# A change to a kernel

A Trainium2 kernel in raw Bass. Each change is traced through the code before it is run; then its result is given, and at the end why.

## The inputs

From the reference program:

~~~python
D_MODEL = 1024
BATCH = 1
SEQ = 256
DEPTH = 1
DEC_BATCH = 8
DEC_SEQ = 8
PAST_LEN = 256
PAGE_SIZE = 128
PLE_DIM = 256
BRANCH_WIDTH = D_MODEL
A_WIDTH = BRANCH_WIDTH
A_GROUPS = 4
A_GROUP_WIDTH = A_WIDTH // A_GROUPS
CHUNK = 128
N_HEADS = 16
HEAD_DIM = BRANCH_WIDTH // N_HEADS
N_KV_HEADS = 4
HEADS_PER_KV = N_HEADS // N_KV_HEADS
CMP_LEN = 32
CMP_STRIDE = 16
CMP_HIDDEN = 256
SEL_LEN = 64
SEL_TOP = 16
SEL_QBLOCK = 64
WINDOW = 512
WIN_QBLOCK = 128
N_BUCKETS = 32
MAX_DISTANCE = 128
N_GROUPS = 4
EXPERTS_PER_GROUP = 8
N_EXPERTS = N_GROUPS * EXPERTS_PER_GROUP
TOP_K = 2
D_EXPERT = 512
MOE_BLOCK = 128
N_KV_SLOTS = 6
N_CACHE_SLOTS = 4
KV_COLS = N_KV_SLOTS * N_KV_HEADS * HEAD_DIM
NSA_GATE_COLS = 3 * N_HEADS
MERGE_GATE_COLS = 2 * D_MODEL
SPLIT_POINTS = (A_WIDTH, 2 * A_WIDTH, 2 * A_WIDTH + BRANCH_WIDTH,
                2 * A_WIDTH + BRANCH_WIDTH + KV_COLS,
                2 * A_WIDTH + BRANCH_WIDTH + KV_COLS + NSA_GATE_COLS)
EPS = 1e-6
NEG = -1e30
~~~

The reference program's inputs, by name, type and shape:

~~~text
x_prompt: float32 [1, 256, 1024]
x_sample: float32 [8, 8, 1024]
cache_kv: float32 [1, 21, 128, 4, 4, 64]
state_win_kv: float32 [1, 8, 256, 2, 4, 64]
page_table: int32 [8, 2]
p_prompt: float32 [1, 1, 256, 256]
p_sample: float32 [1, 8, 8, 256]
rel_bias: float32 [32, 16]
norm_mix: float32 [1, 1024]
w_in: float32 [1, 1024, 6704]
v_norm: float32 [1, 1024]
w_spatial: float32 [1, 4, 128, 128]
b_spatial: float32 [1, 4, 128]
pe_cmp: float32 [1, 2, 32, 64]
w_phi1: float32 [1, 2, 2048, 256]
w_phi2: float32 [1, 2, 256, 64]
w_branch: float32 [1, 2, 1024, 1024]
w_out: float32 [1, 1024, 1024]
norm_ffn: float32 [1, 1024]
w_router_group: float32 [1, 1024, 4]
b_router_group: float32 [1, 4]
w_router_expert: float32 [1, 1024, 32]
b_router_expert: float32 [1, 32]
w_exp_gate: float32 [1, 32, 1024, 512]
w_exp_up: float32 [1, 32, 1024, 512]
w_exp_down: float32 [1, 32, 512, 1024]
norm_ple: float32 [1, 1024]
w_ple_gate: float32 [1, 1024, 1024]
w_ple_proj: float32 [1, 256, 1024]
final_norm: float32 [1024]
~~~

## The kernel

This version passes the check below. Parts that the changes do not touch are left out, as marked.

~~~python
from contextlib import ExitStack
import numpy as np
import concourse.bass as bass
from concourse import mybir
F32 = mybir.dt.float32
I32 = mybir.dt.int32
U32 = mybir.dt.uint32
ALU = mybir.AluOpType
ACT = mybir.ActivationFunctionType
AX = mybir.AxisListType
D = 1024
KT = D // 128
# ... lines 13 to 23 left out
NE, EPG, NG, DE = 32, 8, 4, 512
# ... lines 25 to 29 left out
TILES = ((0, 128), (128, 128), (256, 64))
# ... lines 31 to 63 left out
def psum_plan():
# ... lines 65 to 75 left out
    before, jobs = jobs, []
# ... lines 77 to 111 left out
    def assign(some, banks):
        for n, (name, releases) in enumerate(some):
            bank = banks[n % len(banks)]
# ... lines 115 to 136 left out
def build(nc, x_prompt, x_sample, cache_kv, state_win_kv, page_table, p_prompt, p_sample, rel_bias,
# ... lines 138 to 147 left out
    with ExitStack() as ctx:
        def sb(name, shape, dt=F32):
            return ctx.enter_context(nc.sbuf_tensor(name, shape, dt))
        def sem(name):
            return ctx.enter_context(nc.semaphore(name))
        def scratch(name, shape, dt=F32):
            return nc.dram_tensor(name, shape, dt, kind="Internal").ap()
        ps = ctx.enter_context(nc.psum_tensor("ps", [128, 8, 512], F32))
# ... lines 156 to 166 left out
        stat = sb("stat", [128, 5, 4, 3])
# ... lines 168 to 203 left out
        xn2 = reg_x[:, 0:3072].rearrange("p (t n) -> p t n", t=3)
# ... lines 205 to 207 left out
        ye = [reg_x[:, a:a + 512] for a in (7168, 4096)]
        xg = reg_x[:, 3072:3584]
# ... lines 210 to 242 left out
        p_in = reg_pc[:, 0:768].rearrange("p (t n) -> p t n", t=3)
# ... lines 244 to 265 left out
        bank_full = [sem(f"bank_full{i}") for i in range(8)]
        bank_read = [sem(f"bank_read{i}") for i in range(8)]
        chunk_in = [sem(f"chunk_in{i}") for i in range(9)]
        x_in, diag_ready = [sem(f"x_in{i}") for i in range(3)], sem("diag_ready")
        rs_ready, h_ready = sem("rs_ready"), sem("h_ready")
        ident_in, cst_sem, rows_in, table_in = sem("ident_in"), sem("cst_in"), sem("rows_in"), sem("table_in")
        rel_row, small_w = sem("rel_row"), sem("small_w")
        br_in, w2_in, pg_in = sem("br_in"), sem("w2_in"), [sem(f"pg_in{i}") for i in range(2)]
        selw_ready, sel_turned, selT_ready, combined = sem("selw_ready"), sem("sel_turned"), sem("selT_ready"), sem("combined")
        x_main, cb_shifted = sem("x_main"), sem("cb_shifted")
        hist_in = [sem(f"hist_in{i}") for i in range(NB)]
        keys_in = [sem(f"keys_in{i}") for i in range(2)]
        values_in = [sem(f"values_in{i}") for i in range(2)]
        tab_out, bias_in, mask_in, gate_out, gate_in = sem("tab_out"), sem("bias_in"), sem("mask_in"), sem("gate_out"), sem("gate_in")
        kv_out, out_done = sem("kv_out"), sem("out_done")
        stat_init, sq_done, var_ready, rms_ready, rstd_ready = sem("stat_init"), sem("sq_done"), sem("var_ready"), sem("rms_ready"), sem("rstd_ready")
        xn_dve, xn_act, normed = sem("xn_dve"), sem("xn_act"), sem("normed")
        pe_row, h1_pad, b1_ready = sem("pe_row"), sem("h1_pad"), sem("b1_ready")
        qs_zero, csub, cexp, pc_ready = sem("qs_zero"), sem("csub"), sem("cexp"), sem("pc_ready")
        pp_in, x1_done, kcp_ready, wr_ready = sem("pp_in"), sem("x1_done"), sem("kcp_ready"), sem("wr_ready")
        normalised = sem("normalised")
# ... lines 287 to 293 stand in the diff
            sem("sel_ready"), sem("gathered"), sem("xe_ready"), sem("up_done"), sem("silu_done"), sem("sg_ready"),
            sem("turned"), sem("he_ready"),
# ... lines 296 to 302 stand in the diff
        gain_e_in = sem("gain_e_in")
        blank, blanked, row_put, row_in = sem("blank"), sem("blanked"), sem("row_put"), sem("row_in")
        block = ctx.enter_context(nc.Block())
        def filled(eng, job):
            bank, full, _, _ = plan[job]
            eng.wait_ge(bank_full[bank], full)
            return ps[:, bank, :]
        def release(ins, job):
            ins.then_inc(bank_read[plan[job][0]], 1)
        def evacuated(eng, job):
            bank, _, _, read = plan[job]
            eng.wait_ge(bank_read[bank], read)
# ... lines 315 to 330 left out
        def _(sp):
# ... lines 332 to 434 left out
            with sp.If(most > SLOTS):
                sp.wait_ge(down_done, NE)
                with sp.Fori(0, NE) as e:
                    sp.wait_ge(ov["down"], e * EXTRA + 1)
# ... lines 439 to 442 left out
                sp.wait_ge(ov["down"], NE * EXTRA + 1)
        @block.tensor
        def _(pe):
            def begin(job):
                bank, _, read, _ = plan[job]
                if read:
                    pe.wait_ge(bank_read[bank], read)
# ... lines 450 to 466 left out
            def turned_tile(t):
                t0, rows = TILES[t]
                for half in range(2):
                    pe.wait_ge(x2_done, 2 * t + half + 1)
                    out = begin(("hT3", t, half))
                    for k in range(4):
                        c0 = 512 * half + 128 * k
# ... lines 474 to 693 left out
            def gm_parts(first, count):
                for n in range(first, first + count):
# ... lines 696 to 700 left out
                    c0 = 512 * k + 128 * (m % 4)
# ... lines 702 to 705 left out
            def u_parts(first, count):
                for n in range(first, first + count):
# ... lines 708 to 712 left out
                    c0 = 512 * k + 128 * m
# ... lines 714 to 722 left out
            for i in range(19):
# ... lines 724 to 730 left out
                first = 16 + 2 * i if i < 14 else 44 + 2 * (i - 16)
                if fill:
                    v_part(first)
                if 2 <= i <= 17:
                    j, pair, hh, qt, w_ = unit(i - 2)
                    pe.wait_ge(p_ready, i - 1)
                    for n in range(qt + 1):
                        out = begin(("pt", i - 2, n))
                        for part in range(4):
                            c0 = 512 * n + 128 * part
# ... lines 741 to 744 left out
                if i >= 3:
# ... lines 746 to 750 left out
                    for s in range(2):
                        for kt in range(n_kt):
                            for a in range(2):
                                g, c0 = 2 * pair + a, 128 * ((2 * a + s) * n_kt + kt)
# ... lines 755 to 874 left out
            def turned_half(t, half):
# ... lines 876 to 878 left out
                for k in range(4):
                    c0 = 512 * half + 128 * k
                    last = pe.transpose(out[:, rows * k:rows * k + rows], x[0:rows, t, c0:c0 + 128], ident[0:rows, 0:rows])
                finish(last, ("hT2", t, half))
            def routed(t, half):
                t0, rows = TILES[t]
# ... lines 885 to 887 left out
                out = ps[:, plan[("router", t)][0], :]
# ... lines 889 to 924 left out
            pe.wait_ge(p_in_s, 32)
            for k in range(2):
                turned_p = begin(("ppT", k))
                for t, (t0, rows) in enumerate(TILES):
                    last = pe.transpose(turned_p[:, t0:t0 + rows], p_in[0:rows, t, 128 * k:128 * k + 128], ident[0:rows, 0:rows])
                finish(last, ("ppT", k))
            pe.wait_ge(assigned, 2)
            pe.matmul(out[:, 32:64], upper, chosen[:, 1, :], start=False, stop=False)
# ... lines 933 to 942 stand in the diff
                for m in range(4):
                    last = pe.transpose(ps[:, bank, 128 * m:128 * m + 128], xg[:, 128 * m:128 * m + 128], ident)
                last.then_inc(s_done, 1)
            def turn_sel(i, bank):
                pe.wait_ge(selw_ready, i + 1)
                for t, (t0, rows) in enumerate(TILES):
                    last = pe.transpose(ps[:, bank, t0:t0 + rows], selw[0:rows, t, :], ident[0:rows, 0:rows])
# ... lines 950 to 966 left out
            def down(w_down, hb, out, rows=(0, 1, 2, 3), sg_count=None):
# ... lines 968 to 972 left out
                        last = pe.matmul(out[64 * c:64 * c + 64, :], hb[:, m, :], w[:, m, 512 * c:512 * c + 512],
                                         start=(m == 0), stop=(m == 3))
                return last
            rank_bank = plan["rank"][0]
# ... lines 977 to 987 stand in the diff
                w_gate, w_up = EXPERT_SLOTS[p % 3][0:2]
                first, last_one = keep == -1, keep == 3
                if keep is not None and keep >= 2:
                    pe.wait_ge(selT_ready, keep - 1)
                pe.wait_ge(xe_ready, e + 1)
# ... lines 993 to 1005 stand in the diff
                else:
                    down(slots[w_down], he[1 - par], ps[:, 5 - par, :], (2, 3), e + 1).then_inc(down_done, 1)
                turn_once(ps[:, 6, :]).then_inc(turned, 1)
                if keep in (0, 1, 2):
                    turn_sel(keep, 2 + par)
            def before_down(i, p):
                e, turn_no = i * 6 + p - 1, i * 2 + (p - 1) // 3 + 1
                pe.wait_ge(he_ready, e + 1)
                pe.wait_ge(ye_ready, e + 1)
                slot = EXPERT_SLOTS[(p - 1) % 3][2]
                pe.wait_ge(chunk_in[slot], (turn_no + uses[slot]) * 16)
# ... lines 1017 to 1026 left out
            combine(0, ye[1]).then_inc(combined, 1)
            before_down(NE // 6, NE % 6)
            down(slots[EXPERT_SLOTS[(NE - 1) % 3][2]], he[1], ps[:, 5, :]).then_inc(down_done, 1)
            pe.wait_ge(ye_ready, NE + 1)
            combine(1, ye[0]).then_inc(combined, 1)
            def last_stage():
                pe.wait_ge(ye_ready, NE + 2)
                combine(2, ye[1])
# ... lines 1035 to 1047 left out
            with pe.Else():
                pe.sem_inc(ov["down"], 1)
                pe.wait_ge(ye_ready, NE + 2)
                with pe.Fori(0, NE) as e:
                    for blk in range(EXTRA):
# ... lines 1053 to 1058 stand in the diff
                            pe.wait_ge(ov["chunk1"], (e + 1) * 16)
                            pe.wait_ge(ov["chunk2"], (e + 1) * 16)
                        pe.wait_ge(ov["xe"], n)
                        gate_up(slots[1], slots[2], xe[0], ps[:, 4, :]).then_inc(ov["up"], 1)
                        pe.wait_ge(ov["sg"], n)
                        turn(ps[:, 6, :]).then_inc(ov["turned"], 1)
                        pe.wait_ge(ov["he"], n)
                        down(slots[7], he[0], ps[:, 5, :]).then_inc(ov["down"], 1)
                pe.wait_ge(ov["ye"], NE * EXTRA + 1)
                last_stage()
        @block.scalar
        def _(act):
            chain = [0]
            def link(ins):
                chain[0] += 1
                ins.then_inc(act_chain, 1)
                act.wait_ge(act_chain, chain[0])
# ... lines 1076 to 1080 left out
            def squares(n, src, junk, tile_ready=None):
                act.wait_ge(stat_init, 1)
                for t, (_, rows) in enumerate(TILES):
                    if tile_ready:
                        tile_ready(t)
                    act.activation(junk[0:rows, t, :], src[t][0:rows, :], ACT.Square,
                                   accum_out=stat[0:rows, n, 0, t:t + 1]).then_inc(sq_done, 1)
                act.wait_ge(var_ready, n + 1)
                act.activation(stat[:, n, 2, :], stat[:, n, 1, :], ACT.Sqrt).then_inc(rms_ready, 1)
            def load_sqrt(n):
                act.wait_ge(stat_init, 1)
                link(act.activation(stat[:, n, 2, :], stat[:, 4 if n == 0 else n, 0, :], ACT.Sqrt))
            load_sqrt(0)
            evacuated(act, "cols")
            for k in range(1, KT, 2):
                if k < 7:
                    t = k // 2
                    rows = TILES[t][1]
                    act.wait_ge(x_in[t], 16)
                    act.activation(xn[0:rows, t, :], x[0:rows, t, :], ACT.Square,
                                   accum_out=stat[0:rows, 0, 0, t:t + 1]).then_inc(sq_done, 1)
                src = filled(act, ("hT", k))
                release(act.activation(hT[:, k, :], src[:, 0:N], ACT.Copy, scale=cols[:, k:k + 1]), ("hT", k))
            act.wait_ge(var_ready, 1)
            act.activation(stat[:, 0, 2, :], stat[:, 0, 1, :], ACT.Sqrt).then_inc(rms_ready, 1)
            src = filled(act, ("kv", 0, 1))
            act.wait_ge(rs_ready, 1)
            release(act.activation(kvc[:, :, :, 1, :], src.rearrange("p (s g d) -> p s g d", s=2, g=G), ACT.Copy, scale=rtok[:, 1:2]), ("kv", 0, 1))
            for c in (1, 2):
                src = filled(act, ("kv", c, 1))
                release(act.activation(kvp[:, 1, c - 1, :], src, ACT.Copy, scale=stat[:, 0, 3, 1:2]), ("kv", c, 1))
# ... lines 1112 to 1145 left out
            def copy_v(n):
# ... lines 1147 to 1149 left out
                if t == 2:
                    for half in range(2):
                        c0 = 512 * c + 256 * half
# ... lines 1153 to 1215 left out
            for t, (_, rows) in enumerate(TILES):
# ... lines 1217 to 1227 left out
            def square_row_sums(t):
                rows = TILES[t][1]
                act.wait_ge(x1_done, 2 * (0, 2, 1)[t] + 2)
                act.activation(xn2[0:rows, t, :], x[0:rows, t, :], ACT.Square,
                               accum_out=stat[0:rows, 2, 0, t:t + 1]).then_inc(sq_done, 1)
            def copy_turned(t, half):
                t0, rows = TILES[t]
                src = filled(act, ("hT2", t, half))
                release(act.activation(hT[:, 4 * half:4 * half + 4, t0:t0 + rows],
                                       src[:, 0:4 * rows].rearrange("p (k n) -> p k n", k=4), ACT.Copy), ("hT2", t, half))
            def root(group, ts):
                act.wait_ge(var_ready, 3 + group)
                act.activation(stat[:, 2, 2, ts], stat[:, 2, 1, ts], ACT.Sqrt).then_inc(rms_ready, 1)
# ... lines 1241 to 1243 left out
            for c in range(2):
                src = filled(act, ("xo", c, 2))
                release(act.activation(xo_half[:, c, :], src[64:128, 0:256], ACT.Copy), ("xo", c, 2))
# ... lines 1247 to 1253 left out
            act.activation(xn2[:, 1, :].rearrange("p (c m q) -> p c m q", c=2, m=4), x[:, 1, :].rearrange("p (c q m) -> p c m q", c=2, m=4),
                           ACT.Copy, scale=stat[:, 2, 3, 1:2]).then_inc(xn_act, 1)
            for k in range(2):
                src = filled(act, ("ppT", k))
                release(act.activation(pT[:, k, :], src[:, 0:N], ACT.Copy), ("ppT", k))
# ... lines 1259 to 1263 left out
            act.activation(dl, dl, ACT.Exp).then_inc(dexp, 1)
            def activated(i, par, last_one=False):
                e = i * 2 + par
                act.wait_ge(up_done, e + 1)
                act.activation(sg.rearrange("p (m q) -> p q m", m=4), ps[0:64, 2 + par, :].rearrange("p (q m) -> p q m", m=4), ACT.Silu).then_inc(silu_done, 1)
                if not last_one:
                    act.wait_ge(gathered, e + 2)
                    act.activation(xg, ps[:, 1 - par, :], ACT.Copy).then_inc(xg_ready, 1)
            def result(i, par, first=False):
                act.wait_ge(down_done, i * 2 + par + 1)
                if not first:
                    act.wait_ge(ye_out[par], i * 16)
                act.activation(ye[par], ps[:, 4 + par, :], ACT.Copy).then_inc(ye_ready, 1)
            act.sem_inc(ye_ready, 2)
            act.wait_ge(gathered, 1)
            act.activation(xg, ps[:, 0, :], ACT.Copy).then_inc(xg_ready, 1)
            activated(0, 0)
            activated(0, 1)
            result(0, 0, True)
            activated(1, 0)
            result(0, 1, True)
            activated(1, 1)
            result(1, 0)
            with act.Fori(2, NE // 2 - 1) as i:
# ... lines 1288 to 1297 left out
            act.activation(ye[1], ps[:, 5, :], ACT.Copy).then_inc(ye_ready, 1)
            act.wait_ge(ranked, 1)
            most = act.value_load(route[:, :].bitcast(I32)[0:1, 1019:1020], min_val=0, max_val=N)
            with act.If(most > SLOTS):
                act.wait_ge(combined, 2)
                act.sem_inc(ov["ye"], 1)
                with act.Fori(0, NE) as e:
                    for blk in range(EXTRA):
                        n = e * EXTRA + blk + 1
                        act.wait_ge(ov["gathered"], n)
                        act.activation(xg, ps[:, 4, :], ACT.Copy).then_inc(ov["xg"], 1)
                        act.wait_ge(ov["up"], n)
                        act.activation(sg.rearrange("p (m q) -> p q m", m=4), ps[0:64, 4, :].rearrange("p (q m) -> p q m", m=4), ACT.Silu).then_inc(ov["silu"], 1)
                        act.wait_ge(ov["down"], n + 1)
                        act.wait_ge(ov["out"], n)
                        act.activation(ye[0], ps[:, 5, :], ACT.Copy).then_inc(ov["ye"], 1)
                act.wait_ge(ov["ye"], NE * EXTRA + 1)
            load_sqrt(3)
            act.wait_ge(up_done, NE)
            for t, (t0, rows) in enumerate(TILES):
                if t == 1:
                    src = filled(act, ("cb", 2))
                    release(act.activation(cb_half, src[64:128, :], ACT.Copy), ("cb", 2))
                    evacuated(act, ("cb", 2))
                    act.sem_inc(cb_shifted, 1)
                for c in range(2):
                    src = filled(act, ("pp", c, t))
                    release(act.activation(pp[0:rows, t, 512 * c:512 * c + 512], src[0:rows, :], ACT.Copy), ("pp", c, t))
                act.wait_ge(x2_done, 2 * t + 2)
                act.activation(xn2[0:rows, t, :], x[0:rows, t, :], ACT.Square,
                               accum_out=stat[0:rows, 3, 0, t:t + 1]).then_inc(sq_done, 1)
                src = filled(act, ("hT3", t, 1))
                for k in range(4):
                    ins = act.activation(hT[:, 4 + k, t0:t0 + rows], src[:, rows * k:rows * k + rows], ACT.Copy, scale=cols[:, 20 + k:21 + k])
                release(ins, ("hT3", t, 1))
            act.wait_ge(var_ready, 5)
            act.activation(stat[:, 3, 2, :], stat[:, 3, 1, :], ACT.Sqrt).then_inc(rms_ready, 1)
            act.wait_ge(rstd_ready, 6)
            for t in range(3):
                rows = TILES[t][1]
                rs = stat[0:rows, 3, 3, t:t + 1]
                for c in range(2):
                    src = filled(act, ("pg", c, t))
                    if t == 2:
                        for half in range(2):
                            c0 = 512 * c + 256 * half
                            release(act.activation(pgate[0:64, t, c0:c0 + 256], src[64 * half:64 * half + 64, 0:256], ACT.Sigmoid,
                                                   scale=stat[64 * half:64 * half + 64, 3, 3, 2:3]), ("pg", c, t))
# ... lines 1346 to 1348 left out
                act.activation(ysb[0:rows, t, :], x[0:rows, t, :], ACT.Square,
                               accum_out=stat[0:rows, 4, 0, t:t + 1]).then_inc(sq_done, 1)
                act.wait_ge(var_ready, 6 + t)
                act.activation(stat[:, 4, 2, t:t + 1], stat[:, 4, 1, t:t + 1], ACT.Sqrt).then_inc(rms_ready, 1)
        @block.vector
        def _(dve):
            chain = [0]
            def link(ins):
                chain[0] += 1
                ins.then_inc(dve_chain, 1)
                dve.wait_ge(dve_chain, chain[0])
            def rstd(n, squared=None, count=None, ts=slice(0, 3)):
                dve.wait_ge(sq_done, squared or 3 * (n + 1))
                dve.tensor_scalar(stat[:, n, 1, ts], stat[:, n, 0, ts], 1.0 / D, EPS, ALU.mult, ALU.add).then_inc(var_ready, 1)
                dve.wait_ge(rms_ready, count or n + 1)
                dve.reciprocal(stat[:, n, 3, ts], stat[:, n, 2, ts]).then_inc(rstd_ready, 1)
                dve.wait_ge(rstd_ready, count or n + 1)
            dve.memset(stat[:, :, 0, :], 1.0).then_inc(stat_init, 1)
# ... lines 1367 to 1375 left out
            for t, (_, rows) in enumerate(TILES):
                dve.tensor_scalar(diag[0:rows, t, :], ident[0:rows, :], stat[0:rows, 0, 3, t:t + 1], None, ALU.mult).then_inc(diag_ready, 1)
# ... lines 1378 to 1384 left out
            for c in range(3):
# ... lines 1386 to 1391 left out
                for half in range(2):
                    c0, part = 512 * c + 256 * half, slice(64 * half, 64 * half + 64)
# ... lines 1394 to 1423 left out
            for par in range(2):
                rows = slice(64 * par, 64 * par + 64)
                dve.tensor_copy(kcp[rows, :, par, 0:NC], kcT[rows, :, 0, :]).then_inc(kcp_ready, 1)
# ... lines 1427 to 1484 left out
            dve.tensor_tensor(bn, bn, bs[:, PAST:PAST + NQ].unsqueeze(1).broadcast_to([128, NB * NB, NQ]), ALU.add).then_inc(bsn_ready, 1)
# ... lines 1486 to 1536 left out
            for b in range(NB + 1):
# ... lines 1538 to 1550 left out
                if b < NB:
# ... lines 1552 to 1554 left out
                    release(dve.tensor_tensor(buf[:, :, 0:256].rearrange("p s (l t) -> p s l t", l=2),
                                              src.rearrange("p (s l t) -> p s l t", s=2, l=2), bias, ALU.add), ("ss", b))
                    src = filled(dve, ("sn", b))
                    release(dve.tensor_tensor(buf[:, :, 256:320], src[:, 0:128].rearrange("p (s t) -> p s t", s=2),
                                              bsn[:, b, :].unsqueeze(1).broadcast_to([128, 2, 64]), ALU.add), ("sn", b))
# ... lines 1560 to 1583 left out
            for t, (_, rows) in enumerate(TILES):
                dve.scalar_tensor_tensor(out=v[t][0:rows, :], in0=v[t][0:rows, :], scalar=stat[0:rows, 1, 3, t:t + 1],
                                         in1=gain_v[0:rows, :], op0=ALU.mult, op1=ALU.mult).then_inc(v_ready, 1)
            dve.wait_ge(bmix_ready, 2)
            for m in range(KT):
                src = filled(dve, ("mx", m))
                job = ("mx", m)
                ins = dve.tensor_tensor(mix_tmp, src[:, 0:N], bmix[:, m // 2, :], ALU.add)
                release(ins, job)
                bank, _, read, _ = plan[job]
                dve.wait_ge(bank_read[bank], read + 1)
# ... lines 1595 to 1601 left out
            for m in range(KT):
                src = filled(dve, ("br", 1, m))
                dve.wait_ge(gm_ready, 2)
                evacuated(dve, ("br", 0, m))
# ... lines 1606 to 1612 stand in the diff
            dve.wait_ge(br_in, 64)
            dve.tensor_tensor(wr[:, :, :], wr[:, :, :], cols[:, 8:16].unsqueeze(2).broadcast_to([128, KT, 40]), ALU.mult).then_inc(wr_ready, 1)
            def add_half(t, c):
                src = filled(dve, ("xo", c, t))
                if t < 2:
                    xs = x[:, t, 512 * c:512 * c + 512]
                    release(dve.tensor_tensor(xs, xs, src, ALU.add), ("xo", c, t))
# ... lines 1620 to 1623 left out
                release(dve.tensor_tensor(xs, xs, src[0:64, 0:256], ALU.add), ("xo", c, 2))
                evacuated(dve, ("xo", c, 2))
                xs = x[0:64, 2, 512 * c + 256:512 * c + 512]
                dve.tensor_tensor(xs, xs, xo_half[:, c, :], ALU.add).then_inc(x1_done, 1)
            def copy_turned(t, half):
                t0, rows = TILES[t]
# ... lines 1630 to 1642 left out
            rank_a = route[:, 920:1016].rearrange("p (e t) -> p e t", e=NE)
            rank12, w_more, dest_more = route[:, 108:114], route[:, 114:120], route[:, 120:126]
            mostf = route[:, 1018:1019]
            stored, w_main, we1, we = route[:, 0:6], route[:, 6:12], route[:, 12:15], route[:, 15:18]
# ... lines 1647 to 1650 left out
            def choose(tiles, ts):
                n = len(tiles)
                for t in tiles:
                    rows = TILES[t][1]
                    src = filled(dve, ("router", t))
                    release(dve.scalar_tensor_tensor(out=logits[0:rows, t, :], in0=src[0:rows, 0:40],
                                                     scalar=stat[0:rows, 2, 3, t:t + 1], in1=biasr[0:rows, :],
                                                     op0=ALU.mult, op1=ALU.add), ("router", t))
# ... lines 1659 to 1672 left out
                link(dve.tensor_reduce(se8[:, ts, :], prod[:, ts, :].rearrange("p t (g j) -> p t j g", g=4), AX.X, ALU.add))
# ... lines 1674 to 1678 left out
                link(dve.scalar_tensor_tensor(out=e12[:, :, ts], in0=gf[:, ts].unsqueeze(1).broadcast_to([128, 2, n]),
                                              scalar=float(EPG), in1=i12[:, :, ts], op0=ALU.mult, op1=ALU.add))
# ... lines 1681 to 1686 left out
                return dve.tensor_tensor(aa[:, ts, :], a12[:, 0, ts, :], a12[:, 1, ts, :], ALU.add)
            add_half(0, 0)
            add_half(0, 1)
            copy_turned(0, 0)
            add_half(2, 0)
# ... lines 1692 to 1702 stand in the diff
            add_half(1, 1)
            copy_turned(1, 1)
            rstd(2, 9, 4, slice(1, 2))
# ... lines 1706 to 1711 stand in the diff
                                         ALU.is_equal)
            def times_gain(out, bank=7):
                return dve.tensor_tensor(out.rearrange("p (c m) n -> p m c n", c=2),
# ... lines 1715 to 1720 stand in the diff
            release(dve.tensor_copy(ranks, src[:, 0:96].rearrange("p (t e) -> p t e", t=3)), "rank")
# ... lines 1722 to 1727 stand in the diff
                link(dve.tensor_tensor(tmp, a_, ranks, ALU.mult))
                link(dve.tensor_reduce(i1, tmp, AX.X, ALU.add))
                rk = rank12[:, 3 * k:3 * k + 3]
                link(dve.tensor_scalar(rk, i1, -1.0, None, ALU.add))
                link(dve.scalar_tensor_tensor(out=place[:, 3 * k:3 * k + 3], in0=rk, scalar=float(NE), in1=e_, op0=ALU.mult, op1=ALU.add))
            dve.tensor_copy(placei, place).then_inc(ranked, 1)
            dve.wait_ge(gexp, 1)
            link(dve.tensor_reduce(den, lg4, AX.X, ALU.add))
            link(dve.reciprocal(pg, den))
            dve.wait_ge(dexp, 1)
            link(dve.tensor_scalar(den, dl, 1.0, None, ALU.add))
# ... lines 1739 to 1741 left out
            for k, (e_, a_) in enumerate(((e1, a1), (e2, a2))):
                rk, wm, wk = rank12[:, 3 * k:3 * k + 3], w_more[:, 3 * k:3 * k + 3], (w1_, w2_)[k]
                link(dve.tensor_scalar(stored[:, 3 * k:3 * k + 3], e_, float(STORED), None, ALU.is_lt))
# ... lines 1745 to 1747 left out
                dve.tensor_tensor(w_main[:, 3 * k:3 * k + 3], wk, stored[:, 3 * k:3 * k + 3], ALU.mult)
                link(dve.tensor_scalar(i1, rk, -float(SLOTS), 0.0, ALU.add, ALU.max))
                link(dve.scalar_tensor_tensor(out=dest_more[:, 3 * k:3 * k + 3], in0=e_, scalar=float(MORE), in1=i1, op0=ALU.mult, op1=ALU.add))
            dve.tensor_copy(route[:, :].bitcast(U32)[:, 126:132], dest_more).then_inc(ranked, 1)
            dve.wait_ge(ranked, 3)
            def slot_rows():
                dve.wait_ge(row_in, 32)
                dve.tensor_scalar(slot_row[:, :].bitcast(U32), slot_row[:, :], cst[:, K_HALF:K_HALF + 1], None, ALU.add).then_inc(ranked, 1)
            def weigh_slots(n):
# ... lines 1757 to 1759 left out
                link(dve.tensor_tensor(we, we, we1, ALU.add))
                for t in range(3):
                    ins = dve.tensor_scalar(selw[:, t, :].rearrange("p (a n) -> p a n", a=2),
                                            iota[:, 0:SLOTS].unsqueeze(1).broadcast_to([128, 2, SLOTS]),
                                            rank_a[:, e, t:t + 1], we[:, t:t + 1], ALU.is_equal, ALU.mult)
                ins.then_inc(selw_ready, 1)
            def expert_steps(i, par, last_one=False, keep=None, first=False):
                e = i * 2 + par
                if keep is not None:
                    weigh_slots(keep)
                if not last_one and keep != 2:
                    dve.wait_ge(gathered, e + 1)
                    select(e + 2, sel[par], 0).then_inc(sel_ready, 1)
                dve.wait_ge(silu_done, e + 1)
                dve.wait_ge(up_done, e + 1)
# ... lines 1775 to 1780 stand in the diff
                dve.tensor_copy(he[par].rearrange("p m n -> p (m n)"), ps[:, 6, 0:256]).then_inc(he_ready, 1)
                if first:
                    slot_rows()
                if keep is not None:
                    dve.wait_ge(sel_turned, keep + 1)
                    dve.tensor_copy(selT[keep], ps[:, 2 + par, 0:N]).then_inc(selT_ready, 1)
            expert_steps(0, 0, first=True)
# ... lines 1788 to 1795 left out
            for t, (_, rows) in enumerate(TILES):
                dve.wait_ge(rows_back[t], 32)
                for k in range(2):
                    dve.scalar_tensor_tensor(out=x[0:rows, t, :], in0=gath[k][t][0:rows, :], scalar=w_main[0:rows, 3 * k + t:3 * k + t + 1],
                                             in1=x[0:rows, t, :], op0=ALU.mult, op1=ALU.add).then_inc(x_main, 1)
                    dve.wait_ge(x_main, 2 * t + k + 1)
            most = dve.value_load(route[:, :].bitcast(I32)[0:1, 1019:1020], min_val=0, max_val=N)
            with dve.If(most > SLOTS):
                dve.wait_ge(ye_ready, NE + 2)
                with dve.Fori(0, NE) as e:
# ... lines 1806 to 1811 stand in the diff
                        dve.tensor_tensor(sg.rearrange("p (m q) -> p m q", m=4), sg.rearrange("p (m q) -> p m q", m=4),
                                  ps[64:128, 4, :].rearrange("p (q m) -> p m q", m=4), ALU.mult).then_inc(ov["sg"], 1)
                        dve.wait_ge(ov["turned"], n)
                        dve.tensor_copy(he[0].rearrange("p m n -> p (m n)"), ps[:, 6, 0:256]).then_inc(ov["he"], 1)
                        dve.wait_ge(ov["down"], n + 1)
                dve.wait_ge(ov["rows"], 96)
                for t, (_, rows) in enumerate(TILES):
                    for k in range(2):
                        dve.scalar_tensor_tensor(out=x[0:rows, t, :], in0=gath[k][t][0:rows, :],
                                                 scalar=w_more[0:rows, 3 * k + t:3 * k + t + 1],
                                                 in1=x[0:rows, t, :], op0=ALU.mult, op1=ALU.add).then_inc(ov["added"], 1)
                        dve.wait_ge(ov["added"], 2 * t + k + 1)
            for t, (t0, rows) in enumerate(TILES):
                if t < 2:
                    for c in range(2):
                        xs = x[0:rows, t, 512 * c:512 * c + 512]
                        src = filled(dve, ("cb", t, c))
                        release(dve.tensor_tensor(xs, xs, src, ALU.add), ("cb", t, c))
                        evacuated(dve, ("cb", t, c))
                        dve.sem_inc(x2_done, 1)
                if t == 1:
                    xs = x[0:64, 2, 0:512]
                    src = filled(dve, ("cb", 2))
                    release(dve.tensor_tensor(xs, xs, src[0:64, :], ALU.add), ("cb", 2))
                    evacuated(dve, ("cb", 2))
                    dve.sem_inc(x2_done, 1)
                if t == 2:
                    dve.wait_ge(cb_shifted, 1)
                    xs = x[0:64, 2, 512:1024]
                    dve.tensor_tensor(xs, xs, cb_half, ALU.add).then_inc(x2_done, 1)
                    rstd(3, count=5)
                    dve.tensor_copy(stat[64:128, 3, 3, 2:3], stat[0:64, 3, 3, 2:3]).then_inc(rstd_ready, 1)
# ... lines 1844 to 1847 left out
            for t, (_, rows) in enumerate(TILES):
                for c in range(2):
# ... lines 1850 to 1854 left out
                    dve.tensor_tensor(xs, xs, part, ALU.add).then_inc(y_done, 1)
                dve.wait_ge(sq_done, 13 + t)
                dve.tensor_scalar(stat[:, 4, 1, t:t + 1], stat[:, 4, 0, t:t + 1], 1.0 / D, EPS, ALU.mult, ALU.add).then_inc(var_ready, 1)
                dve.wait_ge(rms_ready, 6 + t)
                link(dve.reciprocal(stat[:, 4, 3, t:t + 1], stat[:, 4, 2, t:t + 1]))
                dve.scalar_tensor_tensor(out=ysb[0:rows, t, :], in0=x[0:rows, t, :], scalar=stat[0:rows, 4, 3, t:t + 1],
                                         in1=gain_f[0:rows, :], op0=ALU.mult, op1=ALU.mult).then_inc(normalised, 1)
        @block.gpsimd
        def _(pool):
# ... lines 1864 to 1923 left out
            pool.dma_start(p_in[:, 0:2, :], p_prompt.rearrange("a b (t p) n -> p (a b t) n", p=128)).then_inc(p_in_s, 16)
            pool.dma_start(p_in[0:64, 2, :], p_sample.rearrange("a b t n -> (a b t) n")).then_inc(p_in_s, 16)
# ... lines 1926 to 1965 left out
            with pool.If(most > SLOTS):
                pool.sem_inc(ov["out"], 1)
                with pool.Fori(0, NE) as e:
                    for blk in range(EXTRA):
                        n = e * EXTRA + blk + 1
                        pool.wait_ge(ov["ye"], n + 1)
                        dst = more_rows[bass.ds(e, 1), SLOTS * blk:SLOTS * (blk + 1)].rearrange("a r n -> (a r) n")
                        pool.dma_start(halves(dst), ye[0]).then_inc(ov["stored"], 16)
                        pool.wait_ge(ov["stored"], n * 16)
# ... lines 1975 to 1977 left out
                pool.wait_ge(ov["added"], 6)
# ... lines 1979 to 2010 left out
~~~

## The check

Each version is built for the chip and then run in the instruction-level simulator with its race detector on. The run must end, and the outputs must be finite and agree with the reference within bounds. A version can fail by a data race, a semaphore race, a deadlock, NaN or inf, wrong values, a read of memory that it has not written, or a refusal by the build. The simulator fills memory that was never written with NaN and refuses most reads of bytes that still belong to an earlier tile.

## Change 1, to the kernel above

~~~diff
--- before.py
+++ after.py
@@ -287,7 +287,7 @@
         v_out, v_gelu, gm_ready = sem("v_out"), sem("v_gelu"), sem("gm_ready")
         neg_max, exp_done, p_ready, bsn_ready = sem("neg_max"), sem("exp_done"), sem("p_ready"), sem("bsn_ready")
         gain_v_in, ws_in_s, bmix_in, bmix_ready, v_ready = sem("gain_v_in"), sem("ws_in"), sem("bmix_in"), sem("bmix_ready"), sem("v_ready")
-        p_in_s, xn2_pad = sem("p_in"), sem("xn2_pad")
+        p_in_s, xg_added = sem("p_in"), sem("xg_added")
         gexp_in, gexp, dexp_in, dexp, assigned, ranked = sem("gexp_in"), sem("gexp"), sem("dexp_in"), sem("dexp"), sem("assigned"), sem("ranked")
         xg_ready, xg_turned = sem("xg_ready"), sem("xg_turned")
         sel_ready, gathered, xe_ready, up_done, silu_done, sg_ready, turned, he_ready, down_done, ye_ready, ye_out = (
@@ -296,7 +296,7 @@
             sem("down_done"), sem("ye_ready"),
             [sem(f"ye_out{i}") for i in range(2)])
         ov = {n: sem("more_" + n) for n in ("chunk0", "chunk1", "chunk2", "sel", "gathered", "xg", "xg_turned", "xe", "up", "silu", "sg", "turned", "he",
-                                            "down", "ye", "stored", "out", "rows", "added")}
+                                            "down", "ye", "added_rows", "stored", "out", "rows", "added")}
         rows_back = [sem(f"rows_back{i}") for i in range(3)]
         gain_f_in, x2_done, y_done = sem("gain_f_in"), sem("x2_done"), sem("y_done")
         act_chain, dve_chain, page_in = sem("act_chain"), sem("dve_chain"), sem("page_in")
@@ -933,10 +933,15 @@
             finish(pe.matmul(out[:, 96:128], ones, chosen[:, 1, :], start=False, stop=True), "rank")
             def gather(bufs, out, s_ready, count, s_done):
                 pe.wait_ge(s_ready, count)
-                for t in range(3):
+                for t in range(2):
                     for c in range(2):
-                        last = pe.matmul(out[64 * c:64 * c + 64, :], bufs[:, t, :], xn2[:, t, 512 * c:512 * c + 512],
-                                         start=(t == 0), stop=(t == 2))
+                        pe.matmul(out[64 * c:64 * c + 64, :], bufs[:, t, :], xn2[:, t, 512 * c:512 * c + 512],
+                                  start=(t == 0), stop=False)
+                for c in range(2):
+                    c0 = 512 * c
+                    pe.matmul(out[64 * c:64 * c + 64, 0:256], bufs[0:64, 2, :], xn2[0:64, 2, c0:c0 + 256], start=False, stop=True)
+                    last = pe.matmul(ps[64 * c:64 * c + 64, 6, 256:512], bufs[64:128, 2, :], xn2[64:128, 2, c0 + 256:c0 + 512],
+                                     start=True, stop=True)
                 last.then_inc(s_done, 1)
             def turn_rows(s_ready, count, s_done, bank=7):
                 pe.wait_ge(s_ready, count)
@@ -977,11 +982,11 @@
             for bank in range(8):
                 if bank != rank_bank:
                     pe.wait_ge(bank_read[bank], plan["expert loop"][bank])
-            pe.wait_ge(xn2_pad, 1)
-            pe.wait_ge(xn_dve, 2)
+            pe.wait_ge(xn_dve, 3)
             pe.wait_ge(xn_act, 1)
             gather(sel[0], ps[:, 0, :], sel_ready, 1, gathered)
             evacuated(pe, "rank")
+            pe.wait_ge(xg_added, 1)
             turn_rows(xg_ready, 1, xg_turned)
             def expert(i, p, keep=None):
                 e, par, turn_no = i * 6 + p, p % 2, i * 2 + p // 3 + 1
@@ -993,13 +998,15 @@
                 for slot in (w_gate, w_up):
                     pe.wait_ge(chunk_in[slot], (turn_no + uses[slot]) * 16)
                 gate_up(slots[w_gate], slots[w_up], xe[par], ps[:, 2 + par, :]).then_inc(up_done, 1)
+                if not first:
+                    before_down(i, p)
                 if not last_one:
                     gather(sel[1 - par], ps[:, 1 - par, :], sel_ready, e + 2, gathered)
                 if not first:
-                    before_down(i, p)
                     w_down = EXPERT_SLOTS[(p - 1) % 3][2]
                     down(slots[w_down], he[1 - par], ps[:, 5 - par, :], (0, 1))
                 if not last_one:
+                    pe.wait_ge(xg_added, e + 2)
                     turn_rows(xg_ready, e + 2, xg_turned)
                 if first:
                     pe.wait_ge(sg_ready, 1)
@@ -1053,6 +1060,7 @@
                         n = e * EXTRA + blk + 1
                         gather(sel[0], ps[:, 4, :], ov["sel"], n, ov["gathered"])
                         pe.wait_ge(ov["ye"], n)
+                        pe.wait_ge(ov["added_rows"], n)
                         turn_rows(ov["xg"], n, ov["xg_turned"], 5)
                         if blk == 0:
                             pe.wait_ge(ov["chunk0"], (e + 1) * 16)
@@ -1606,7 +1614,6 @@
                 release(dve.tensor_tensor(gmT[1][:, m, :], src[:, 0:N], gmT[1][:, m, :], ALU.mult), ("br", 1, m))
                 evacuated(dve, ("br", 1, m))
                 dve.tensor_tensor(mergedT[:, m, :], mergedT[:, m, :], gmT[1][:, m, :], ALU.add).then_inc(normed, 1)
-            dve.memset(xn2[64:128, 2, :], 0.0).then_inc(xn2_pad, 1)
             dve.memset(wr[:, :, 4:8], 0.0)
             dve.memset(biasr[:, 4:8], -3e38)
             link(dve.memset(route[:, 0:120], 0.0))
@@ -1692,11 +1699,13 @@
             add_half(2, 1)
             copy_turned(2, 0)
             rstd(2, 8, 3, slice(0, 3, 2))
-            for t in (0, 2):
-                rows = TILES[t][1]
-                dve.tensor_scalar(xn2[0:rows, t, :].rearrange("p (c m q) -> p c m q", c=2, m=4),
-                                  x[0:rows, t, :].rearrange("p (c q m) -> p c m q", c=2, m=4),
-                                  stat[0:rows, 2, 3, t:t + 1], None, ALU.mult).then_inc(xn_dve, 1)
+            dve.tensor_scalar(xn2[:, 0, :].rearrange("p (c m q) -> p c m q", c=2, m=4),
+                              x[:, 0, :].rearrange("p (c q m) -> p c m q", c=2, m=4),
+                              stat[:, 2, 3, 0:1], None, ALU.mult).then_inc(xn_dve, 1)
+            for r in range(2):
+                dve.tensor_scalar(xn2[64 * r:64 * r + 64, 2, :].rearrange("p (c m q) -> p c m q", c=2, m=4)[:, :, 2 * r:2 * r + 2, :],
+                                  x[0:64, 2, :].rearrange("p (c q m) -> p c m q", c=2, m=4)[:, :, 2 * r:2 * r + 2, :],
+                                  stat[0:64, 2, 3, 2:3], None, ALU.mult).then_inc(xn_dve, 1)
             add_half(1, 0)
             link(choose((0, 2), slice(0, 3, 2)))
             dve.tensor_tensor(route[:, 920:952], aa[:, 0, :], aa[:, 2, :], ALU.add).then_inc(assigned, 1)
@@ -1706,6 +1715,7 @@
             choose((1,), slice(1, 2)).then_inc(assigned, 1)
             src = filled(dve, "rank")
             link(dve.tensor_tensor(rank_a.rearrange("p e t -> p t e"), aa, src[:, 0:96].rearrange("p (t e) -> p t e", t=3), ALU.mult))
+            link(dve.tensor_copy(rank_a[64:128, :, 2], rank_a[0:64, :, 2]))
             def select(e, buf, first):
                 return dve.tensor_tensor(buf, iota[:, first:first + SLOTS].unsqueeze(1).broadcast_to([128, 3, SLOTS]),
                                          rank_a[:, bass.ds(e, 1), :].rearrange("p a t -> p (a t)").unsqueeze(2).broadcast_to([128, 3, SLOTS]),
@@ -1715,6 +1725,8 @@
                                          ps[:, bank, :].rearrange("p (m c n) -> p m c n", m=4, c=2),
                                          gain_e[:, :].rearrange("p (c m) -> p m c", c=2).unsqueeze(3).broadcast_to([128, 4, 2, SLOTS]),
                                          ALU.mult)
+            def add_rows():
+                return dve.tensor_tensor(xg[:, 256:512], xg[:, 256:512], ps[:, 6, 256:512], ALU.add)
             select(0, sel[0], 0).then_inc(sel_ready, 1)
             select(1, sel[1], 0).then_inc(sel_ready, 1)
             link(dve.tensor_reduce(mostf, src[:, 96:128], AX.X, ALU.max))
@@ -1722,6 +1734,8 @@
             dve.tensor_copy(route[:, :].bitcast(I32)[:, 1019:1020], mostf).then_inc(ranked, 1)
             evacuated(dve, "rank")
             dve.wait_ge(gain_e_in, 16)
+            dve.wait_ge(xg_ready, 1)
+            add_rows().then_inc(xg_added, 1)
             dve.wait_ge(xg_turned, 1)
             times_gain(xe[0]).then_inc(xe_ready, 1)
             for k, (e_, a_) in enumerate(((e1, a1), (e2, a2))):
@@ -1775,6 +1789,8 @@
                 dve.tensor_tensor(sg.rearrange("p (m q) -> p m q", m=4), sg.rearrange("p (m q) -> p m q", m=4),
                                   ps[64:128, 2 + par, :].rearrange("p (q m) -> p m q", m=4), ALU.mult).then_inc(sg_ready, 1)
                 if not last_one:
+                    dve.wait_ge(xg_ready, e + 2)
+                    add_rows().then_inc(xg_added, 1)
                     dve.wait_ge(xg_turned, e + 2)
                     times_gain(xe[1 - par]).then_inc(xe_ready, 1)
                 dve.wait_ge(turned, e + 1)
@@ -1806,6 +1822,8 @@
                     for blk in range(EXTRA):
                         n = e * EXTRA + blk + 1
                         select(e, sel[0], SLOTS * (blk + 1)).then_inc(ov["sel"], 1)
+                        dve.wait_ge(ov["xg"], n)
+                        add_rows().then_inc(ov["added_rows"], 1)
                         dve.wait_ge(ov["xg_turned"], n)
                         times_gain(xe[0], 5).then_inc(ov["xe"], 1)
                         dve.wait_ge(ov["silu"], n)
~~~

### Trace

1. The hunks in order.
- Semaphore `xn2_pad` is replaced by `xg_added`, and `ov["added_rows"]` is new.
- `gather`: tiles 0 and 1 are as before. Tile 2 is split into a matmul from partitions 0:64 into `out[64c:64c+64, 0:256]` and one from partitions 64:128 into `ps[64c:64c+64, 6, 256:512]`.
- PE start: the `xn2_pad` wait goes, `xn_dve` goes from 2 to 3, and a wait `xg_added >= 1` is added.
- `expert`: `before_down` moves ahead of `gather`, and a wait `xg_added >= e + 2` comes before `turn_rows`.
- PE overflow loop: wait `ov["added_rows"] >= n`.
- DVE: the memset of `xn2[64:128, 2, :]` is removed.
- DVE: `xn2` tile 2 is written in two pieces, r = 0, 1, at partitions 64r.
- DVE: `rank_a[0:64, :, 2]` is copied to `rank_a[64:128, :, 2]`.
- `add_rows`: `xg[:, 256:512] += ps[:, 6, 256:512]`, called at the start, in `expert_steps` and in the overflow loop.

2. Is unwritten `xn2` read once the memset is gone? With the `(c m q)` layout, q = 128, so m = 0, 1 are columns 512c to 512c+255 and m = 2, 3 are 512c+256 to 512c+511. Piece r = 0 writes partitions 0:64 at m 0:2, and r = 1 writes partitions 64:128 at m 2:4. The new matmuls read `xn2[0:64, 2, c0:c0 + 256]` and `xn2[64:128, 2, c0 + 256:c0 + 512]`, exactly those bytes. `xn_dve` now gets 1 + 2 = 3 increments, matching the wait of 3. The only wait tied to the memset, `xn2_pad`, is removed with it. Nothing unwritten is read here.

3. Are the values of the split right? `bufs[64:128, 2, :]` comes from `select`, which reads `rank_a`. The linked copy puts the tile-2 ranks on partitions 64:128 before the first `select`, so both halves pick the same tokens. Columns 0:256 of `out` get tiles 0, 1 and 2. Columns 256:512 get tiles 0 and 1, and `add_rows` adds the tile-2 part from bank 6 after ACT copies `out` into `xg`. The c = 0 and c = 1 `start=True` matmuls write different quadrants. The arithmetic is complete. `weigh_slots` also reads `rank_a[:, e, 2]`, but `turn_sel` transposes only `selw[0:rows, t, :]`, which is 0:64 for tile 2.

4. Are the operands legal? Each matmul has lhsT and rhs on the same start partition, 0 or 64, and its output starts at 0 or 64. In piece r = 1 the input and the scalar both start at partition 0. `add_rows` has one SBUF input and one PSUM input, in fp32. The passing code already moves data from 0:64 to 64:128 on DVE in the `stat[64:128, 3, 3, 2:3]` copy, which has the same form as the new `rank_a` copy. Columns 256:512 of `out` never see `stop=True`. The Trainium skill, "PSUM — Partial Sum Buffer", says the last-matmul flag has no observable effect on hardware. How the simulator treats such columns is not stated.

5. Can two row tiles write one bank at once inside `gather`? The same page warns that different row tiles may not write one bank together. The rows 0:64 matmul writes `out` (bank 0, 1 or 4) and the rows 64:128 matmul writes bank 6, so those two differ. The rows 0:64 matmul directly follows full 128-row matmuls into the same `out` bank. These share rows 0:64 of the array, so they are not disjoint row tiles.

6. Bank 6, PE write in `gather` against the DVE `he` copy out of `ps[:, 6, 0:256]`. In expert e, PE now runs `before_down(i, p)` first, where the local e is one lower, so it waits for `he_ready >= e`. That is the copy from DVE step e-1, and it covers `turn_once` of expert e-1.
- e = 0: no earlier copy exists. The first `gather` is behind `bank_read[bank]` for every bank but the rank bank. The bank number of "rank" is left out.
- e = 1: waits for `he_ready >= 1`.
- e = 30: waits for `he_ready >= 30`.
- e = 31: no gather.

The moved wait closes this.

7. Bank 6, PE write against the previous `add_rows` read. The gather in expert e follows PE's own wait `xg_added >= e + 1`, made in expert e-1, or the new wait of 1 for e = 0. That increment sits on the `add_rows` that read the previous gather, so the order holds. `turn_once(ps[:, 6, :])` in expert e comes after `pe.wait_ge(xg_added, e + 2)`, so it cannot overlap the read either. For e = 31 the last `add_rows`, count 32, was waited for in expert 30. The read in `add_rows` follows `xg_ready >= e + 2`, which ACT raises after `gathered >= e + 2`. That increment is attached to the last bank-6 matmul, and matmuls complete in program order on TensorE.

8. `xg` in SBUF. ACT writes it after `gathered >= e + 2`. That gather comes after PE waited `xg_added >= e + 1` and `xe_ready >= e + 1`, and the latter follows `xg_turned >= e + 1`. So both the earlier add and the earlier transposes are complete. `add_rows` follows `xg_ready`, and `turn_rows` follows `xg_added`. The chain is whole.

9. Does the earlier `before_down` close a cycle? At expert e, PE waits for `he_ready >= e`, `ye_ready >= e` and a weight chunk.
- `he_ready >= e` needs `turned >= e` and DVE's earlier waits `xg_ready >= e + 1` and `xg_turned >= e + 1`. PE meets all of these in expert e-1.
- `ye_ready` starts at 2. For e = 3 it needs `result(0, 0)`, which waits for `down_done >= 1` from expert 1 and stands after `activated(0, 1)`, needing `gathered >= 3` from expert 1. For e = 4, `result(0, 1)` stands after `activated(1, 0)`, needing `gathered >= 4` from expert 2. No wait reaches the gather of expert e.
- The SP lines that load the down chunk are left out.
- At the start, DVE waits for `xg_ready >= 1` after releasing "rank" and raising `sel_ready`, so the first gather can run.

Counts: `xg_added` gets 1 + 31 = 32 increments, and the largest wait is 30 + 2 = 32. All come from DVE engine instructions.

10. Overflow loop, if taken. Gather n writes bank 6 after PE waited `ov["he"] >= n - 1` and `ov["added_rows"] >= n - 1` in the previous trip. For n = 1, DVE raises `ov["sel"]` after its last `he` copy and after `ye_ready >= NE + 2`. `turn(ps[:, 6, :])` follows the new `added_rows` wait. Trips 1 through `NE * EXTRA` are ordered.

11. Weighing. No printed line gives an unwritten read, a wrong sum, a count mismatch or a cycle. The riskiest new access is the `gather` write into `ps[..., 6, 256:512]` beside the DVE `he` copy from the same bank. It is closed by `pe.wait_ge(he_ready, e + 1)` in the moved `before_down`. Residual doubt lies in columns 256:512 of `out`, which never see `stop=True`, and in left-out lines about the rank bank and the weight chunks. The version is expected to pass.

Verdict before the run: it passes the check (chance of passing: 66 in 100).

### Result

The version passed the check. It also gave the right result on a Trainium2 chip.

## Why change 1 passed

A near version failed with a data race:

~~~text
PsumBankConflict: PSUM bank conflict (core 0): DVE READ(ps) and the earlier Activation READ(ps) both use PSUM bank 0, partitions 0-31, and nothing orders them: the earlier instruction is Activation instruction #249 and engine DVE is only synchronized with Activation instructions through #248.
Prior Instruction I-4872 : ACT Activation out=[dt.float32@reg_xh_set+3072:[[12032, 128], [1, 256]]] in=[dt.float32@ps_set:[[4096, 128], [1, 256]], 0, 1, 0] func=ActivationFunctionType.Copy  update:S[xg_ready]++1
[cut]
~~~

From that version to this one (the hunks that bear on the fault; 4 others are left out):

~~~diff
--- before.py
+++ after.py
@@ -1277,6 +1277,5 @@
                 if not last_one:
                     act.wait_ge(gathered, e + 2)
-                    act.activation(xg[:, 256:512], ps[:, 6, 256:512], ACT.Copy).then_inc(xg_half, 1)
-                    act.activation(xg[:, 0:256], ps[:, 1 - par, 0:256], ACT.Copy).then_inc(xg_ready, 1)
+                    act.activation(xg, ps[:, 1 - par, :], ACT.Copy).then_inc(xg_ready, 1)
             def result(i, par, first=False):
                 act.wait_ge(down_done, i * 2 + par + 1)
@@ -1286,6 +1285,5 @@
             act.sem_inc(ye_ready, 2)
             act.wait_ge(gathered, 1)
-            act.activation(xg[:, 256:512], ps[:, 6, 256:512], ACT.Copy).then_inc(xg_half, 1)
-            act.activation(xg[:, 0:256], ps[:, 0, 0:256], ACT.Copy).then_inc(xg_ready, 1)
+            act.activation(xg, ps[:, 0, :], ACT.Copy).then_inc(xg_ready, 1)
             activated(0, 0)
             activated(0, 1)
@@ -1729,6 +1726,6 @@
                                          gain_e[:, :].rearrange("p (c m) -> p m c", c=2).unsqueeze(3).broadcast_to([128, 4, 2, SLOTS]),
                                          ALU.mult)
-            def add_rows(bank):
-                return dve.tensor_tensor(xg[:, 256:512], xg[:, 256:512], ps[:, bank, 256:512], ALU.add)
+            def add_rows():
+                return dve.tensor_tensor(xg[:, 256:512], xg[:, 256:512], ps[:, 6, 256:512], ALU.add)
             select(0, sel[0], 0).then_inc(sel_ready, 1)
             select(1, sel[1], 0).then_inc(sel_ready, 1)
@@ -1738,6 +1735,6 @@
             evacuated(dve, "rank")
             dve.wait_ge(gain_e_in, 16)
-            dve.wait_ge(xg_half, 1)
-            add_rows(0).then_inc(xg_added, 1)
+            dve.wait_ge(xg_ready, 1)
+            add_rows().then_inc(xg_added, 1)
             dve.wait_ge(xg_turned, 1)
             times_gain(xe[0]).then_inc(xe_ready, 1)
@@ -1793,6 +1790,6 @@
                                   ps[64:128, 2 + par, :].rearrange("p (q m) -> p m q", m=4), ALU.mult).then_inc(sg_ready, 1)
                 if not last_one:
-                    dve.wait_ge(xg_half, e + 2)
-                    add_rows(1 - par).then_inc(xg_added, 1)
+                    dve.wait_ge(xg_ready, e + 2)
+                    add_rows().then_inc(xg_added, 1)
                     dve.wait_ge(xg_turned, e + 2)
                     times_gain(xe[1 - par]).then_inc(xe_ready, 1)
~~~

The exposed place is `add_rows`, a new DVE read of PSUM beside ACT's copy of the gathered bank. The deciding rule is in the Trainium skill, "PSUM — Partial Sum Buffer": two engines on one bank and quadrant collide, even read against read at disjoint columns.

In this version ACT copies the whole gathered bank, `act.activation(xg, ps[:, 0, :], ACT.Copy).then_inc(xg_ready, 1)`. DVE waits `dve.wait_ge(xg_ready, 1)` and then reads `ps[:, 6, 256:512]`, a bank that no printed ACT line reads in the expert stage. That wait also orders the add after ACT's write of `xg` and, through `gathered`, after the bank-6 matmuls.

The near version swapped the roles. ACT first copied bank 6 and raised `xg_half`, then copied `ps[:, 0, 0:256]` and raised `xg_ready`. DVE waited only for `xg_half`, and `add_rows(0)` read columns 256:512 of bank 0. The message's prior instruction, I-4872, is that second copy: 256 columns into `reg_xh_set+3072`, updating `xg_ready`. It is Activation #249, and DVE is synchronized only through #248, likely the `xg_half` copy. The DVE read is likely `add_rows(0)` before the expert loop; `add_rows(1 - par)` forms the same pair on bank 0 when `par` is 1. By the skill page the two reads could also collide on a chip where they overlap in time (not run).

The trace in hindsight. Steps 6 to 8 decided it: `he_ready`, `xg_added` and `xg_ready` order the new accesses to bank 6 and `xg`. Step 7 quotes the wait the near version lacked, but the trace never tested ACT's read against DVE's read of one bank; no run tests the access that step 11 ranks riskiest without its wait.

Step 5 rested on an inference about row tiles. Its "directly follows" holds only for c = 0; for c = 1 the rows 0:64 matmul follows the bank-6 matmul, which is still a different bank. Steps 6 and 9 rested on left-out lines: the rank bank, the chunk loads, and the last expert being 31. The simulator and chip results settle those doubts and the one on columns 256:512 for these inputs. Whether step 10's overflow branch was taken is not shown.

To carry over. When a change adds a DVE read of PSUM next to an ACT copy out of PSUM, list the bank each one reads. If the bank and quadrant are shared, check that something orders the two, such as a DVE wait on the increment attached to that ACT instruction itself, even for two reads at disjoint columns.
